# A change to a kernel

A Trainium2 kernel in raw Bass. Each change is traced through the code before it is run; then its result is given, and at the end why.

## The inputs

From the reference program:

~~~python
D_MODEL = 1024
BATCH = 1
SEQ = 256
DEPTH = 2
PLE_DIM = 256
MLA_HEADS = 8
MLA_NOPE = 64
MLA_ROPE = 32
MLA_V = 64
MLA_QK = MLA_NOPE + MLA_ROPE
MLA_Q_LORA = 384
MLA_KV_LORA = 128
ROPE_THETA = 10000.0
Q_BLOCK = 128
FNET_GROUPS = 4
GQA_Q_HEADS = 8
GQA_KV_HEADS = 2
GQA_GROUP = GQA_Q_HEADS // GQA_KV_HEADS
GQA_HEAD_DIM = 64
WINDOW = 128
WIN_BLOCK = 128
FFN_DIM = -(-8 * D_MODEL // (3 * 256)) * 256
RMS_EPS = 1e-6
IN_SPLITS = (MLA_Q_LORA, MLA_KV_LORA, MLA_ROPE,
             GQA_Q_HEADS * GQA_HEAD_DIM, GQA_KV_HEADS * GQA_HEAD_DIM, GQA_KV_HEADS * GQA_HEAD_DIM,
             D_MODEL, D_MODEL, D_MODEL)
IN_COLS = sum(IN_SPLITS)
N_HEADS = 16
HEAD_DIM = 64
ATTN_DIM = N_HEADS * HEAD_DIM
ROT_DIM = HEAD_DIM // 4
ROPE_THETA_2 = 500000.0
D_FF = 2816
FFN_RESIDUAL_WEIGHT = 0.5
N_A_LAYERS = DEPTH // 2
N_B_LAYERS = DEPTH - N_A_LAYERS
DILATION_PAIRS = ((128, 1), (512, 4), (2048, 16))
MOBA_BLOCK = 256
MOBA_TOPK = 3
MOBA_Q_CHUNK = 32
def setup_inputs(seed=0):
    out = dict(first_inputs(seed))
    for name, value in second_inputs(seed + 1).items():
        if name != "x":
            out[name + "_2"] = value
    return out
def setup_inputs(seed=0):
    import zlib
    import numpy as np
    out = dict(_drawn_inputs(seed))
    spreads = {}
    factors = {'mla_q_norm': 3.635,
     'gqa_sink': 5.743,
     'ffn1_norm_2': 8.0,
     'mix_norm_2': 8.0,
     'ffn2_norm_2': 8.0,
     'kv_norm_2': 8.0,
     'final_norm_2': 2.727}
    for name, (base, spread) in spreads.items():
        noise = np.random.default_rng([zlib.crc32(name.encode()), seed]).standard_normal(out[name].shape)
        drawn = base * np.exp(spread * noise) if base else spread * noise
        out[name] = __import__('jax').numpy.asarray(drawn.astype(out[name].dtype))
    for name, factor in factors.items():
        out[name] = (out[name] * factor).astype(out[name].dtype)
    return out
~~~

## The kernel

This version passes the check below. Parts that the changes do not touch are left out, as marked.

~~~python
import math
from collections import namedtuple
from contextlib import ExitStack
import numpy as np
import concourse.bass as bass
from concourse import mybir
P = 128
S = 256
T = S // P
D = 1024
DT = D // P
DEPTH = 2
# ... lines 13 to 15 left out
NOPE, ROPE, VD = 64, 32, 64
# ... lines 17 to 19 left out
G_HD, G_KV = 64, 2
# ... lines 21 to 34 left out
SLOTS = 3
UW = 2048
NYQ = FW // 2
FCOLS = FW + 2
BIG = 1e30
# ... lines 40 to 47 left out
U_Z, U_UQ, U_UKV, U_DFT = 0, 6, 8, 9
# ... lines 49 to 70 left out
COLUMNS = NCH - 2
# ... lines 72 to 83 left out
START_COL = D
START_POS = START_COL + DT
# ... lines 86 to 91 left out
PER_LAYER = dict(
# ... lines 93 to 95 left out
    first_hi=2, mask_abs=1, p_hi=1, p_lo=1, squared=14, inverse=14, gain_in=48, aux_in=32, silu=2 * T + COLUMNS,
    inner_hi=COLUMNS, inner_lo=COLUMNS, times=2 * COLUMNS, low_half=2 * COLUMNS, spread=T,
    h_ready=6, c_ready=2, x_ready=6, e_ready=2, merged=2,
# ... lines 99 to 141 left out
    def __init__(self, before=None, amid=None, rest=None, seam=False, rows_first=(), in_parts=None, part_there=None):
        self.before = before or (lambda t, kt: None)
        self.amid = amid or (lambda t, kt: None)
        self.rest = rest or (lambda t, kt: None)
        self.seam = seam
        self.rows_first = rows_first
        self.in_parts = in_parts
        self.part_there = part_there
AT_ONCE = Ready()
# ... lines 151 to 153 left out
        self.layer = None
        self.chunk = None
    def at(self, name, n):
        key = {"landed": "landed", "gain_in": "gain_in"}.get(name.rstrip("0123456789"), name)
        per = PER_LAYER[key]
        if self.layer is None:
            v = DEPTH * per + n
        elif n >= 0:
            v = self.layer * per + n
        else:
            assert DEPTH == 2
            v = self.layer * (per + n)
        if self.chunk is not None:
            v = v + self.chunk * PER_CHUNK[key]
        return v if key in BY_DMA else v + BASE
# ... lines 169 to 187 left out
def two_blocks(nc, A, out):
    ctx = ExitStack()
    with ctx:
# ... lines 191 to 195 left out
        raw = sb("raw", [P, SLOTS, UW])
        whi = sb("whi", [P, SLOTS, UW], F32R)
        wlo = sb("wlo", [P, SLOTS, UW], F32R)
# ... lines 199 to 201 left out
        act_hi, act_lo = both[:, :, 0, :], both[:, :, 1, :]
# ... lines 203 to 207 left out
        prob = sb("prob", [P, PROBS, T, S])
# ... lines 209 to 267 left out
        ht = h[:, :].rearrange("p (t n) -> p t n", t=T)
        junk = prob[:, :, :, :].rearrange("p a t n -> p (a t n)")
        start_in = junk[:, 0:START_WORDS]
        first_cols = start_in[:, 0:D]
        first_col = start_in[:, START_COL:START_POS]
# ... lines 273 to 289 left out
        def scale_places(w):
            flat = q2[:, 0, :] if w.layer is None else dist_at
# ... lines 292 to 294 left out
        def sem(name):
            if name not in sems:
                sems[name] = ctx.enter_context(nc.semaphore(name))
            return sems[name]
        counted = [sem(name) for name in PER_LAYER if name not in BY_DMA]
        landed = [sem(f"landed{s}") for s in range(SLOTS)]
        s_in = {n: sem(f"in_{n}") for n in ("start", "turned1", "x0", "x1", "const", "mask", "out", "out_r")}
        s_first = [sem(f"first_in{u}") for u in range(2)]
        s_setup = sem("setup")
        s_setup_g = sem("setup_g")
        s_parts = sem("parts")
        s_ident = sem("ident_ready")
        s_end_left = sem("end_left")
        s_out_half = sem("out_half")
        s_added_half = sem("added_half")
        s_row_half = sem("row_half")
        s_split_half = sem("split_half")
        s_end_added = sem("end_added")
        s_end_squared = sem("end_squared")
# ... lines 314 to 320 stand in the diff
        def unit_words(u):
            if u < U_UQ:
                c = u // 2
                return 4 * (Z_CUTS[c + 1] - Z_CUTS[c])
            if u < U_UKV:
                return 3 * (H1 * QK // 2)
            return {U_UKV: 1024, U_DFT: 2 * 3 * FCOLS}.get(u, UW)
        @blk.sync
        def _(sp):
            w = Place()
            def load(u, parts):
                sp.wait_ge(sem("lo"), w.at("lo", u - SLOTS + 1))
                assert len(parts) == 2
                for dst, src in parts:
# ... lines 335 to 338 left out
            def wide(u, name, li, k0, n0=0):
                v = u_view(raw, u, 2, D)
                load(u, [(v[:, k:k + 1, :], block(name, li, k0 + k, 1, n0, D)) for k in range(2)])
            def ffn_units(u, names, li):
                wg, wu, wd = names
                def gu(u, k0, n0):
                    v = raw[:, u % SLOTS, :].rearrange("p (k g n) -> p k g n", k=4, g=2)
                    parts = []
                    for g, name in enumerate((wg, wu)):
                        src = A[name][bass.ds(li, 1), k0 * P:(k0 + 4) * P, bass.ds(n0, CH)]
                        parts.append((v[:, :, g, :], src.rearrange("a (k p) n -> p (a k) n", p=P)))
                    load(u, parts)
                def down(u, row0):
                    v = u_view(raw, u, 2, D)
                    parts = []
                    for k in range(2):
                        src = A[wd][bass.ds(li, 1), bass.ds(row0 + k * P, P), :]
                        parts.append((v[:, k, :], src.rearrange("a p n -> p (a n)")))
                    load(u, parts)
# ... lines 358 to 373 left out
            def first_loads():
                sp.dma_start(start_in, A["start"][:, :]).then_inc(s_in["start"], 16)
                for j in range(2):
                    v = u_view(raw, j, 4, Z_CUTS[1])
# ... lines 378 to 380 left out
                sp.dma_start(ht[:, 1, :], A["second"][:, :]).then_inc(s_in["turned1"], 16)
            def row_load(t):
                sp.dma_start(xs[:, t, :], A["x"][0, t * P:(t + 1) * P, :]).then_inc(s_in[f"x{t}"], 16)
# ... lines 384 to 386 left out
            def late_load():
                sp.dma_start(cs2[:, :, :, :], A["trig2"][:, :, :].rearrange("c (t p) n -> p c t n", p=P))\
                    .then_inc(s_in["const"], 16)
            for li in range(DEPTH):
                w.layer = li
                if li == 0:
                    first_loads()
                for c in range(3):
                    n0, cols = Z_CUTS[c], Z_CUTS[c + 1] - Z_CUTS[c]
                    for j in range(2):
                        if (li, c) == (0, 0):
                            continue
                        v = u_view(raw, 2 * c + j, 4, cols)
# ... lines 400 to 407 left out
                for j in range(2):
                    cols = H1 * QK // 2
                    v = u_view(raw, U_UQ + j, 3, cols)
                    load(U_UQ + j, [(v[:, 0:2, :], block("w_uq", li, 0, 2, j * cols, cols)),
                                    (v[:, 2:3, :], block("w_uq", li, 2, 1, j * cols, cols))])
                v = u_view(raw, U_UKV, 1, D)
                load(U_UKV, [(v[:, :, n:n + 512], block("w_ukv", li, 0, 1, n, 512)) for n in (0, 512)])
                v = u_view(raw, U_DFT, 2, 3 * FCOLS)
# ... lines 416 to 456 left out
            for j in range(4):
                v = u_view(raw, u + j, 2, D)
# ... lines 459 to 464 left out
            for i in range(4):
                v = u_view(raw, u + 4 + i, 4, D // 2)
# ... lines 467 to 473 left out
            sp.dma_start(out[0, 0:P, :], ht[:, 0, :]).then_inc(s_in["out"], 16)
            sp.wait_ge(sem("result"), 2)
            sp.dma_start(out[0, P:S, 0:512], ht[:, 1, 0:512]).then_inc(s_in["out"], 16)
            sp.wait_ge(s_in["out"], 16 * T)
            sp.wait_ge(s_in["out_r"], 16)
        @blk.tensor
        def _(pe):
# ... lines 481 to 487 left out
            def unit_there(u):
                pe.wait_ge(sem("lo"), w.at("lo", u + 1))
            def unit_hi_there(u):
                pe.wait_ge(sem("hi"), w.at("hi", u + 1))
            def turn_hi_there(k):
                flags = TURN_HI2 if w.layer is None else TURN_HI1
                pe.wait_ge(sem("turn_hi"), w.at("turn_hi", flags[:k + 1].count("1")))
            def product(parts, start, stop, weights_lo=None, amid=None, rows_lo=None, rows_first=False, half=None,
                        by_turns=False):
                def by_lo_weights(last_pass):
                    if weights_lo is not None:
                        weights_lo()
                    for i, (outs, hi, lo, whs, wls) in enumerate(parts):
                        if amid is not None:
                            amid(i)
                        for o, a in zip(outs, wls):
                            last = nc.tensor.matmul(o, hi, a, start=False,
                                                    stop=last_pass and stop and i == len(parts) - 1)
                    return last
                def by_lo_rows(last_pass):
                    if rows_lo is not None:
                        rows_lo()
                    for i, (outs, hi, lo, whs, wls) in enumerate(parts):
                        for o, a in zip(outs, whs):
                            last = nc.tensor.matmul(o, lo, a, start=False,
                                                    stop=last_pass and stop and i == len(parts) - 1)
                    return last
                if by_turns:
                    for c in range(2):
                        some = parts[c * len(parts) // 2:(c + 1) * len(parts) // 2]
                        if c == 1:
                            half()
                        for i, (outs, hi, lo, whs, wls) in enumerate(some):
                            for o, a in zip(outs, whs):
                                nc.tensor.matmul(o, hi, a, start=start and c == 0 and i == 0, stop=False)
                        if c == 0:
                            rows_lo()
# ... lines 525 to 527 left out
                for i, (outs, hi, lo, whs, wls) in enumerate([] if by_turns else parts):
                    if half is not None and 2 * i == len(parts):
# ... lines 530 to 532 left out
                if rows_first:
                    if not by_turns:
                        by_lo_rows(False)
                    return by_lo_weights(True)
                by_lo_weights(False)
                return by_lo_rows(True)
            def low_weights_there(u, ready):
                if ready.in_parts == u:
                    ready.part_there()
                else:
                    unit_there(u)
            def unit_product(u, t, kt, parts, start, stop, ready=None, by_halves=False):
                ready = ready or AT_ONCE
                if t == 0:
                    if by_halves:
                        pe.wait_ge(sem("first_hi"), w.at("first_hi", u + 1))
                    elif ready.seam:
                        unit_hi_there(u)
# ... lines 551 to 561 stand in the diff
                bank = ps[:, 2 + k % 2 if bank is None else bank, :]
                for j in range(n):
                    last = nc.tensor.transpose(bank[0:rows, j * P:(j + 1) * P], src(j), ident[:, :])
                last.then_inc(sem("turn_done"), 1)
            def stay_warm(n, bank=0):
                for _ in range(n):
                    nc.tensor.transpose(ps[:, bank, 0:P], ident[:, :], ident[:, :])
            def rows(k, name, n, src=None, ahead=AHEAD_TWO, first_turned=False, rows_first=(), in_parts=None,
                     part_there=None, second_turned=False):
                src = ht if src is None else src
                turned = [first_turned, second_turned]
                def turn_half(g):
                    turned[0] = True
                    turn(k + g, lambda j: src[:, 0, (4 * g + j) * P:(4 * g + j + 1) * P], 4)
# ... lines 576 to 581 left out
                def before(t, kt):
                    if kt == 0:
                        turn_tile(t)
                    if kt % 4 == 0:
                        turn_hi_there(k + 2 * t + kt // 4)
                def amid(t, kt):
                    if kt == ahead:
                        turn_tile(1)
                        if in_parts is not None and t == 0:
                            unit_there(in_parts)
                def rest(t, kt):
                    if kt % 4 == 0:
                        was_read("turn", k + 2 * t + kt // 4)
                turn_tile.half = turn_half
                return Ready(before, amid, rest, True, rows_first, in_parts, part_there), turn_tile
            def wide_job(u, units, hf, hi, lo, ready=None, late=None):
                for j0 in range(0, units, 2):
                    for t in range(T):
                        for j in range(j0, min(j0 + 2, units)):
# ... lines 601 to 604 left out
                            vh, vl = u_view(whi, u + j, 2, D), u_view(wlo, u + j, 2, D)
# ... lines 606 to 615 left out
            def ffn(u, gu, tn, hf, ready, between=None, by_columns=False):
                def gate_up(u, gu, ready=None):
                    def tile(t, units=range(2)):
                        if 0 in units:
                            free_before("gu", gu + t)
                        for j in units:
                            vh, vl = u_view(whi, u + j, 4, 512), u_view(wlo, u + j, 4, 512)
                            last = unit_product(u + j, t, 4 * j,
                                                [([ps[:, t, :]], act_hi[:, 4 * j + k, t * P:(t + 1) * P],
                                                  act_lo[:, 4 * j + k, t * P:(t + 1) * P], [vh[:, k, :]], [vl[:, k, :]])
# ... lines 626 to 639 left out
                def columns(u, gu, first=False):
                    def split_there(buf, half):
                        return buf[:, (u + half) % SLOTS, :].rearrange("p (k g n) -> p k g n", k=4, g=2)
                    def high(half, g):
                        unit_hi_there(u + half)
                        vh = split_there(whi, half)
                        for j in range(CH // P):
                            if half == 0 and first and g == 0:
# ... lines 648 to 653 left out
                            elif half == 0 and j == 0 and not first:
# ... lines 655 to 696 left out
                def down(u, c, tiles=range(T), between=None):
# ... lines 698 to 703 left out
                    for t in tiles:
# ... lines 705 to 710 left out
                        last = product([(outs, hi[:, k, t * P:(t + 1) * P], lo[:, k, t * P:(t + 1) * P],
                                         [vh[:, k, n * 512:(n + 1) * 512] for n in range(2)],
                                         [vl[:, k, n * 512:(n + 1) * 512] for n in range(2)]) for k in range(2)],
                                       start, stop, rows_lo=between)
# ... lines 715 to 836 left out
            def layer1():
                ready = rows(TN_MIX, "h_ready", 0, ahead=AHEAD_ONE, first_turned=True, second_turned=w.layer == 0,
                             rows_first=(0, 4) if w.layer == 0 else (4,), in_parts=U_Z + 1 if w.layer else None,
# ... lines 840 to 847 left out
                for c in range(3):
                    cols = Z_CUTS[c + 1] - Z_CUTS[c]
                    for t in range(T):
# ... lines 851 to 858 left out
                        for j in range(2):
                            u = U_Z + 2 * c + j
                            vh, vl = u_view(whi, u, 4, cols), u_view(wlo, u, 4, cols)
                            last = unit_product(u, t, 4 * j,
# ... lines 863 to 865 left out
                                                by_halves=c == 0)
# ... lines 867 to 870 left out
                for j in range(2):
# ... lines 872 to 874 left out
                    for t in range(T):
# ... lines 876 to 878 left out
                        last = product([([ps[:, 4 + 2 * t, 0:cols]], co_hi[:, k, t * P:(t + 1) * P],
                                         co_lo[:, k, t * P:(t + 1) * P], [vh[:, k, :]], [vl[:, k, :]])
                                        for k in range(3)], True, True,
                                       weights_lo=(lambda: unit_there(u)) if t == 0 else None)
# ... lines 883 to 893 left out
                for t in range(T):
                    free_before("half", HF_UKV + t)
                    last = product([([ps[:, 4 + 2 * t + n, :] for n in range(2)],
# ... lines 897 to 899 left out
                                   weights_lo=(lambda: unit_there(U_UKV)) if t == 0 else None)
                    last.then_inc(sem("half_done"), 1)
                dh, dl = u_view(whi, U_DFT, 2, 3 * FCOLS), u_view(wlo, U_DFT, 2, 3 * FCOLS)
                def over_width(g, between=None):
                    for t in range(T):
# ... lines 905 to 908 left out
                        last = product([([ps[:, 4 + 2 * (hf % 2), 0:FCOLS]], act_hi[:, 2 * g + k, t * P:(t + 1) * P],
                                         act_lo[:, 2 * g + k, t * P:(t + 1) * P],
                                         [dh[:, k, 0:FCOLS]], [dl[:, k, 0:FCOLS]]) for k in range(2)], True, True,
                                       weights_lo=(lambda: unit_there(U_DFT)) if (g, t) == (0, 0) else None)
                        last.then_inc(sem("half_done"), 1)
                def over_tokens(g):
# ... lines 915 to 922 left out
                    parts = []
# ... lines 924 to 954 left out
                for i in range(H1):
                    n, odd = i // (H1 // G_KV), i % 2
                    part = slice(G_HD * odd, G_HD * (odd + 1))
# ... lines 958 to 1006 left out
                for t in range(T):
                    if t == 1:
                        was_read("half", HF_OUT)
                    last = product([([ps[:, 4 * t + n, :] for n in range(2)],
# ... lines 1011 to 1013 left out
                                   True, True, amid=(lambda i: turn_first(0) if i == 1 else None) if t == 0 else None)
# ... lines 1015 to 1066 left out
            def beside(steps, ready=None):
                first = ready or AT_ONCE
                def amid(t, kt):
                    first.amid(t, kt)
                    if (t, kt) in steps:
                        steps[t, kt]()
                return Ready(first.before, amid, first.rest, first.seam)
            def heads_here(sc):
                nonlocal tn
                heads = []
                for i in range(H2):
                    part = slice(HD2 * (i % 2), HD2 * (i % 2 + 1))
# ... lines 1079 to 1082 left out
            def value_block(c, j, t, hi, lo, steps=None):
# ... lines 1084 to 1089 left out
                def amid(k):
                    if steps and (j, t, k) in steps:
                        steps[j, t, k]()
# ... lines 1093 to 1124 left out
            def mix(heads, pair, hi, lo, steps, nth):
# ... lines 1126 to 1151 left out
                pe.wait_ge(sem("h_ready"), w.at("h_ready", hr - 1))
# ... lines 1153 to 1189 left out
        def _(act):
            w = Place()
            done = [0]
            def split(n, halves=False, ended=False):
                for _ in range(n):
# ... lines 1195 to 1204 left out
                    words = unit_words(u) if w.layer is not None else UW
                    in_two = halves or (w.layer is not None and UNITS1 <= u < UNITS1 + 2)
                    half = words // 2 if in_two else 0
                    if in_two:
                        nc.scalar.activation(whi[:, u % SLOTS, 0:half], raw[:, u % SLOTS, 0:half], ACT.Copy)\
                            .then_inc(s_split_half if ended else sem("first_hi"), 1)
# ... lines 1211 to 1213 left out
                        .then_inc(sem("hi"), 1)
                    done[0] += 1
            def turned_hi(k, dst, n=4, bank=None):
                act.wait_ge(sem("turn_done"), w.at("turn_done", k + 1))
                bank = 2 + k % 2 if bank is None else bank
                nc.scalar.activation(dst, ps[:, bank, 0:n * P].rearrange("p (j c) -> p j c", j=n),
                                     ACT.Copy).then_inc(sem("turn_hi"), 1)
            def turned_copy(k, dst, n=4, rows=P, bank=None):
                act.wait_ge(sem("turn_done"), w.at("turn_done", k + 1))
                bank = 2 + k % 2 if bank is None else bank
                nc.scalar.activation(dst, ps[0:rows, bank, 0:n * P].rearrange("p (j c) -> p j c", j=n),
                                     ACT.Copy).then_inc(sem("turn_read_a"), 1)
# ... lines 1226 to 1233 left out
            def square(n, src, scale=None):
                words = src.shape[-1]
                act.wait_ge(sem("squared"), w.at("squared", n))
                nc.scalar.activation(junk[:, 0:words], src, ACT.Square, scale=scale or float(words) ** -0.5,
                                     accum_out=stat[:, stat_of(w, n), 0:1])\
                    .then_inc(sem("squared"), 1)
            def inverse_there(n):
                act.wait_ge(sem("inverse"), w.at("inverse", n + 1))
            def ffn(gu, tn, norm, between=None):
# ... lines 1243 to 1251 left out
                def columns_hi(n):
                    act.wait_ge(sem("times"), w.at("times", nth * 2 * COLUMNS + n))
                    nc.scalar.activation(hid_hi[:, :, :], hid[:, :, :], ACT.Copy).then_inc(sem("inner_hi"), 1)
# ... lines 1255 to 1295 left out
            def exps(i, scale=None, sink_h=None, causal=False):
# ... lines 1297 to 1304 left out
                for t in range(T):
                    cols = (t + 1) * P if causal else S
                    src = prob[:, i % PROBS, t, 0:cols] if scale is None else ps[:, i % 2, t * S:t * S + cols]
                    last = nc.scalar.activation(prob[:, i % PROBS, t, 0:cols], src, ACT.Exp, bias=nm[:, t:t + 1],
                                                scale=scale or (-1.0 if causal else 1.0),
                                                accum_out=sm[:, t:t + 1])
                last.then_inc(sem("expd" if scale is None else "score_read_a"), 1)
            def probs_turned(sc, tn, causal):
# ... lines 1313 to 1318 left out
                else:
                    nc.scalar.activation(probs_place(sc, False), bank, ACT.Copy).then_inc(sem("turn_read_a"), 1)
            def pair_hi(pair, dst):
                act.wait_ge(sem("pair_done"), w.at("pair_done", pair + 1))
                src = ps[:, 3 if w.layer is None else 5 + 2 * (pair % 2), 0:S]
                nc.scalar.activation(dst, src, ACT.Copy).then_inc(sem("pair_hi"), 1)
# ... lines 1325 to 1327 left out
            def layer1():
# ... lines 1329 to 1351 left out
                def split_part(c):
# ... lines 1353 to 1357 left out
                    part = slice(c * unit_words(u) // 2, (c + 1) * unit_words(u) // 2)
                    ins = nc.scalar.activation(whi[:, u % SLOTS, part], raw[:, u % SLOTS, part], ACT.Copy)
                    if c == 1:
                        ins.then_inc(sem("hi"), 1)
# ... lines 1362 to 1407 left out
                def other(x):
# ... lines 1409 to 1415 left out
                    if x in (1, 3):
                        for t in range(T):
                            half_there(HF_GB + x - 1 + t)
                            n0 = x // 2 * (D // 2)
                            nc.scalar.activation(gate[:, t, n0:n0 + D // 2], half_bank(HF_GB + x - 1 + t),
                                                 ACT.Sigmoid, scale=scale_of(w, t)).then_inc(sem("half_read_a"), 1)
# ... lines 1422 to 1443 left out
                for gate_hf, before in ((HF_GA, ("half_read_v", 6 + 12 + 4)), (HF_GC, ("merged", 2))):
                    split(2)
                    for t in range(T):
                        half_there(gate_hf + t)
                        act.wait_ge(sem(before[0]), w.at(before[0], before[1] - 1 + t))
                        nc.scalar.activation(gate[:, t, :], half_bank(gate_hf + t, 2), ACT.Sigmoid, scale=scale_of(w, t))\
# ... lines 1450 to 1454 left out
                nc.scalar.activation(hid_hi[:, :, :], probT[:, 0, :, :], ACT.Copy).then_inc(sem("p_hi"), 1)
# ... lines 1456 to 1460 left out
                def copy_proj(t):
                    half_there(HF_PROJ + t)
                    src = ps[:, 4 * t:4 * t + 2, :].rearrange("p b n -> p (b n)")
                    nc.scalar.activation(gate[:, t, :], src, ACT.Copy).then_inc(sem("half_read_a"), 1)
                def square_half(n, hf, scale=None):
                    half_there(hf)
                    square(n, half_bank(hf, 2), scale)
# ... lines 1468 to 1492 left out
                        .then_inc(sem("half_read_a"), 1)
                def square_e(n, t):
                    act.wait_ge(sem("e_ready"), w.at("e_ready", t + 1))
                    square(n, eb[:, t, :])
                gate_e(0)
                square_e(12, 0)
                split(1)
                gate_e(1)
                turned_rows_hi(len(TURN1) + TN_MIX, (0,))
                square_e(13, 1)
                split(1)
                turned_rows_hi(len(TURN1) + TN_MIX, (1,))
                square_x(14, 0, 5)
# ... lines 1506 to 1523 stand in the diff
            act.wait_ge(s_in["x1"], 16)
            with act.Fori(0, DEPTH) as li:
                w.layer = li
                done[0] = SLOTS + 1
                layer1()
                assert done[0] == UNITS1 + SLOTS + 1, done
            w.layer = None
            done[0] = SLOTS + 1
            sq, tn, hf, gu, hv = T, 0, 0, 0, 0
            def square_tile(ready, t):
                act.wait_ge(sem("half_read_v"), w.at("half_read_v", ready + t + 1))
                square(sq + t, xs[:, t, :])
            def next_rows(again=False, dst=act_hi, was_split=False):
# ... lines 1537 to 1553 left out
            def copy_out(dst, norm, early=None, between=None):
# ... lines 1555 to 1559 left out
                for t in range(T):
                    half_there(hf + t)
                    inverse_there(norm + t)
                    nc.scalar.activation(dst[:, t, :], half_bank(hf + t, 2), ACT.Identity, scale=scale_of(w, norm + t))\
# ... lines 1564 to 1569 left out
            def copy_values(c, t, norm):
                half_there(hf + 2 * c + t)
                nc.scalar.activation(v2[:, t, c * 512:(c + 1) * 512], half_bank(hf + 2 * c + t), ACT.Identity,
                                     scale=scale_of(w, norm + t)).then_inc(sem("half_read_a"), 1)
# ... lines 1574 to 1638 left out
                    act.wait_ge(sem("squared"), w.at("squared", n))
                where = stat[:, stat_of(w, n if c == 0 else n - T), 0:1]
                nc.scalar.activation(junk[:, cols], xs[:, 1, cols], ACT.Square, scale=float(D) ** -0.5,
                                     accum_out=where).then_inc(sem("squared") if c == 0 else s_end_squared, 1)
# ... lines 1643 to 1647 left out
            act.dma_start(out[0, P:S, 512:D], ht[:, 1, 512:D]).then_inc(s_in["out_r"], 16)
        @blk.vector
        def _(dve):
# ... lines 1651 to 1657 left out
            def split(n):
                for _ in range(n):
# ... lines 1660 to 1662 left out
                    dve.wait_ge(sem("hi"), w.at("hi", u + 1))
                    words = unit_words(u) if w.layer is not None else UW
                    nc.vector.tensor_tensor(wlo[:, u % SLOTS, 0:words], raw[:, u % SLOTS, 0:words],
                                            whi[:, u % SLOTS, 0:words].bitcast(F32), ALU.subtract)\
                        .then_inc(sem("lo"), 1)
                    done[0] += 1
            def rest(dst, src, hi):
                return nc.vector.tensor_tensor(dst, src, hi.bitcast(F32), ALU.subtract)
            hi_n = [0]
            def turned_lo(k, dst, hi, n=4, bank=None):
                hi_n[0] += 1
                dve.wait_ge(sem("turn_hi"), w.at("turn_hi", hi_n[0]))
                bank = 2 + k % 2 if bank is None else bank
                rest(dst, ps[:, bank, 0:n * P].rearrange("p (j c) -> p j c", j=n), hi)\
                    .then_inc(sem("turn_read_v"), 1)
            def turned_copy(k, dst, n=4, rows=P, bank=None):
                dve.wait_ge(sem("turn_done"), w.at("turn_done", k + 1))
                bank = 2 + k % 2 if bank is None else bank
                nc.vector.tensor_copy(dst, ps[0:rows, bank, 0:n * P].rearrange("p (j c) -> p j c", j=n))\
                    .then_inc(sem("turn_read_v"), 1)
# ... lines 1683 to 1702 left out
            def ffn(gu, tn, norm, share, first=None, then=None):
# ... lines 1704 to 1720 left out
                def gate_columns():
                    add_low(1, hid, 0)
                    rows = scale_row.unsqueeze(1).to_broadcast([P, CH // P, S])
                    nc.vector.tensor_tensor(hid[:, :, :], hid[:, :, :], rows, ALU.mult).then_inc(sem("times"), 1)
# ... lines 1725 to 1729 left out
                def columns_lo():
                    dve.wait_ge(sem("inner_hi"), w.at("inner_hi", nth * COLUMNS + 1))
                    rest(hid_lo[:, :, :], hid[:, :, :], hid_hi[:, :, :]).then_inc(sem("inner_lo"), 1)
# ... lines 1733 to 1771 left out
            def shifts(i, add=None, scale=1.0, sink_h=None, causal=False):
                mx, nm, _, _, _ = soft_of(i)
                dve.wait_ge(sem("score_done"), w.at("score_done", i + 1))
                if add is None:
                    link(nc.vector.tensor_reduce(mx, ps[:, i % 2, :].rearrange("p (t n) -> p t n", t=T),
                                                 AX.X, ALU.max))
                    nc.vector.tensor_scalar(nm, mx, -scale, None, ALU.mult).then_inc(sem("shift"), 1)
# ... lines 1779 to 1813 left out
            def pair_lo(pair, dst, hi):
                dve.wait_ge(sem("pair_hi"), w.at("pair_hi", pair + 1))
                src = ps[:, 3 if w.layer is None else 5 + 2 * (pair % 2), 0:S]
                rest(dst, src, hi).then_inc(sem("pair_read_v"), 1)
            def residual(n, g, hf, t):
                scaled(n, g, ht[:, t, :], half_bank(hf, 2)).then_inc(sem("half_read_v"), 1)
# ... lines 1820 to 1823 left out
            def gained_half(n, g, hf, t, norm):
                dve.wait_ge(sem("squared"), w.at("squared", n + 1))
                dve.wait_ge(sem(f"gain_in{g % 2}"), w.at(f"gain_in{g % 2}", 16 * ((g + 1) // 2)))
                nc.vector.scalar_tensor_tensor(ht[:, t, :], half_bank(hf, 2), scale_of(w, norm), gains[:, g % 2, :],
                                               ALU.mult, ALU.mult).then_inc(sem("half_read_v"), 1)
            def add_inverse(n, hf, t):
# ... lines 1830 to 1832 left out
                nc.vector.scalar_tensor_tensor(xs[:, t, :], ht[:, t, :], stat[:, stat_of(w, n), 1:2], xs[:, t, :],
                                               ALU.mult, ALU.add).then_inc(sem("x_ready"), 1)
            def norm_x(g, t, ready):
                dve.wait_ge(sem("x_ready"), w.at("x_ready", ready))
                gained(g, ht[:, t, :], xs[:, t, :]).then_inc(sem("h_ready"), 1)
            def layer1():
# ... lines 1839 to 1849 left out
                def rotate_keys():
# ... lines 1851 to 1866 left out
                    nc.vector.tensor_tensor(kfull[:, :, :, NOPE + r:QK], c_.to_broadcast(full),
                                            d.to_broadcast(full), ALU.add).then_inc(sem("k_ready"), 1)
# ... lines 1869 to 1900 left out
                def split_part(c):
                    u = done[0]
                    dve.wait_ge(sem("hi"), w.at("hi", u + 1))
                    half = unit_words(u) // 2
                    part = (slice(None), u % SLOTS, slice(c * half, (c + 1) * half))
                    ins = rest(wlo[part], raw[part], whi[part])
                    if c == 1:
                        ins.then_inc(sem("lo"), 1)
                        done[0] += 1
                def absolute_distances():
                    nc.vector.scalar_tensor_tensor(mask[:, :, :], mask[:, :, :], -1.0, mask[:, :, :],
                                                   ALU.mult, ALU.max).then_inc(sem("mask_abs"), 1)
# ... lines 1913 to 2031 left out
                rest(hid_lo[:, :, :], probT[:, 0, :, :], hid_hi[:, :, :]).then_inc(sem("p_lo"), 1)
                add_branch(0, HF_GC, HF_BC, "h_ready")
                turned_rows_lo(TN_MERGE, 0)
                assert done[0] == U_OUT + 1
                dve.wait_ge(sem("hi"), w.at("hi", U_OUT + 2))
                kept = [(slice(None), (U_OUT + 1) % SLOTS, slice(c * UW // 2, (c + 1) * UW // 2)) for c in range(2)]
                rest(wlo[kept[0]], raw[kept[0]], whi[kept[0]]).then_inc(sem("out_lo"), 1)
                add_branch(1, HF_GC + 1, HF_BC + 1, "h_ready")
                rest(wlo[kept[1]], raw[kept[1]], whi[kept[1]]).then_inc(sem("lo"), 1)
# ... lines 2041 to 2065 left out
                def embed(t):
                    _, name, k = w.read("half", HF_PG + t)
                    dve.wait_ge(sem(name), w.at(name, k))
                    nc.vector.tensor_tensor(eb[:, t, :], eb[:, t, :], gate[:, t, :], ALU.mult)\
                        .then_inc(sem("e_ready"), 1)
                def embed_rows(t, cols=D):
                    dve.wait_ge(sem("e_ready"), w.at("e_ready", t + 1))
                    nc.vector.tensor_tensor(eg[:, t, 0:cols], eb[:, t, 0:cols], row_next[:, 0:cols], ALU.mult)\
                        .then_inc(sem("v_link"), 1)
                    links[0] += 1
                def next_row(n, t):
# ... lines 2077 to 2080 left out
                    nc.vector.scalar_tensor_tensor(ht[:, t, :], eg[:, t, :], stat[:, stat_of(w, n), 1:2], xg[:, t, :],
                                                   ALU.mult, ALU.add).then_inc(sem("h_ready"), 1)
# ... lines 2083 to 2091 left out
                nc.vector.tensor_tensor(row_next[:, :], gains[:, 0, :], gains[:, 1, :], ALU.mult)\
# ... lines 2093 to 2101 left out
                dve.wait_ge(sem("hi"), w.at("hi", u + 1))
                kept = [(slice(None), u % SLOTS, slice(c * UW // 2, (c + 1) * UW // 2)) for c in range(2)]
                rest(wlo[kept[0]], raw[kept[0]], whi[kept[0]]).then_inc(sem("seam_lo"), 1)
# ... lines 2105 to 2109 left out
                rest(wlo[kept[1]], raw[kept[1]], whi[kept[1]]).then_inc(sem("lo"), 1)
                done[0] += 1
                add_embedded(12, 0)
                turned_rows_lo(len(TURN1) + TN_MIX, 1)
                u = done[0]
                assert u == UNITS1 + 2
                dve.wait_ge(sem("hi"), w.at("hi", u + 1))
                kept = [(slice(None), u % SLOTS, slice(c * UW // 2, (c + 1) * UW // 2)) for c in range(2)]
                rest(wlo[kept[0]], raw[kept[0]], whi[kept[0]]).then_inc(sem("second_lo"), 1)
                add_embedded(13, 1)
                rest(wlo[kept[1]], raw[kept[1]], whi[kept[1]]).then_inc(sem("lo"), 1)
                done[0] += 1
            def turn_of(i):
                return TN_HEAD + i if w.layer is not None else head_turns[i]
            half_hi = 0
# ... lines 2125 to 2153 stand in the diff
                n_parts[0] += 1
            dve.wait_ge(s_posk, 16)
            for src, dst in ((posk[:, :], ki), (posq, posi)):
                parts(nc.vector.tensor_scalar(dst[:, 0, :], src, 12, None, ALU.arith_shift_right))
                parts(nc.vector.tensor_scalar(dst[:, 1, :], src, 4095, None, ALU.bitwise_and))
            dve.wait_ge(s_parts, n_parts[0])
            parts(nc.vector.tensor_copy(kf, ki))
            parts(nc.vector.tensor_copy(posf[:, 1:3, :], posi[:, :, :]))
            assert n_parts[0] == PART_STEPS
            split(1)
            with dve.Fori(0, DEPTH) as li:
                w.layer = li
                done[0], links[0], hi_n[0] = SLOTS, 0, 2 * T
# ... lines 2167 to 2169 left out
                assert hi_n[0] == PER_LAYER["turn_hi"] + 2 * T, hi_n
            w.layer = None
            done[0], links[0], hi_n[0] = SLOTS, 0, 2 * T
            n, tn, hf, gu = T, 0, 0, 0
            head_turns = {}
            def norm_tile(t, added=None):
# ... lines 2176 to 2178 left out
                gained(n // 2, ht[:, t, :], xs[:, t, :]).then_inc(sem("h_ready"), 1)
            def add_tile(t, scale):
                half_there(hf + t)
                if scale is None:
                    nc.vector.tensor_tensor(xs[:, t, :], xs[:, t, :], half_bank(hf + t, 2), ALU.add)\
                        .then_inc(sem("half_read_v"), 1)
                else:
                    nc.vector.scalar_tensor_tensor(xs[:, t, :], half_bank(hf + t, 2), fold[:, t:t + 1], xs[:, t, :],
                                                   ALU.mult, ALU.add).then_inc(sem("half_read_v"), 1)
            def first_tile_by_halves(nth):
                for c in range(2):
                    cols = slice(c * 512, (c + 1) * 512)
# ... lines 2191 to 2202 left out
                    nc.vector.tensor_tensor(ht[:, 0, cols], xs[:, 0, cols], gains[:, g % 2, cols], ALU.mult)\
                        .then_inc(s_row_half if c == 0 else sem("h_ready"), 1)
            def split_half(c):
# ... lines 2206 to 2209 left out
                    dve.wait_ge(sem("hi"), w.at("hi", u + 1))
                cols = slice(c * UW // 2, (c + 1) * UW // 2)
                ins = nc.vector.tensor_tensor(wlo[:, u % SLOTS, cols], raw[:, u % SLOTS, cols],
                                              whi[:, u % SLOTS, cols].bitcast(F32), ALU.subtract)
                if c == 1:
                    ins.then_inc(sem("lo"), 1)
# ... lines 2216 to 2218 left out
            def add_and_norm(scale=None, lo=act_lo, hi=act_hi):
                nonlocal n, tn, hf
                if scale is None:
# ... lines 2222 to 2225 left out
                add_tile(1, scale)
# ... lines 2227 to 2245 left out
            def attend(sc, mask_n):
                nonlocal tn
                dve.wait_ge(s_in["mask"], 16 * mask_n)
# ... lines 2249 to 2296 left out
            scaled(n, n // 2, ht[:, 0, :], xs[:, 0, :]).then_inc(sem("result"), 1)
            g = n // 2
            for c, there in ((0, s_end_left), (1, None)):
# ... lines 2300 to 2302 left out
                else:
                    dve.wait_ge(there, 1)
                nc.vector.scalar_tensor_tensor(xs[:, 1, cols], ps[:, 6 + c, :], fold[:, 1:2], xs[:, 1, cols],
                                               ALU.mult, ALU.add).then_inc(s_end_added, 1)
# ... lines 2307 to 2314 left out
        def _(pool):
# ... lines 2316 to 2322 left out
                pool.wait_ge(sem("squared"), w.at("squared", n + 1))
# ... lines 2324 to 2332 left out
            def rotate(src, dst, c, s, n_heads, half, ready, at=0, multiplied=None):
                tiles = src[0].shape[1]
                words = tiles * n_heads * half
# ... lines 2336 to 2354 left out
            def distances():
                n_parts = [PART_STEPS]
                def parts(ins):
# ... lines 2358 to 2374 left out
            def layer1(li):
# ... lines 2376 to 2404 left out
                for i in range(H1):
                    if i >= 2:
                        pool.wait_ge(sem("score_read_v"), w.at("score_read_v", i - 1))
                    nc.gpsimd.tensor_tensor(alibi[:, i % 2], mask[:, :, :],
                                            slopes[:, i:i + 1].unsqueeze(2).to_broadcast([P, T, S]),
                                            ALU.mult).then_inc(sem("alibi"), 1)
# ... lines 2411 to 2450 left out
            pool.wait_ge(s_in["start"], 16)
            words = T * (ROPE // 2)
# ... lines 2453 to 2505 left out
            def load_mask(k):
                pool.dma_start(mask[:, :, :], A["masks"][k, :, :].rearrange("(t p) n -> p t n", p=P))\
                    .then_inc(s_in["mask"], 16)
            pool.wait_ge(s_in["const"], 16)
# ... lines 2510 to 2524 left out
            pool.wait_ge(sem("squared"), w.at("squared", n + 2))
# ... lines 2526 to 2531 left out
def host_constants():
# ... lines 2533 to 2550 left out
    first = np.where(count > 0, np.log(np.maximum(count, 1)) * HD2 ** 0.5, -BIG)
# ... lines 2552 to 2558 left out
def device_arrays(inputs):
# ... lines 2560 to 2576 left out
    first_col = arrays["gains"][0].reshape(DT, P).T
# ... lines 2578 to 2599 left out
~~~

## The check

Each version is built for the chip and then run in the instruction-level simulator with its race detector on. The run must end, and the outputs must be finite and agree with the reference within bounds. A version can fail by a data race, a semaphore race, a deadlock, NaN or inf, wrong values, a read of memory that it has not written, or a refusal by the build. The simulator fills memory that was never written with NaN and refuses most reads of bytes that still belong to an earlier tile.

## Change 1, to the kernel above

~~~diff
--- before.py
+++ after.py
@@ -314,7 +314,7 @@
         s_end_gained = sem("end_gained")
         s_end_result = sem("end_result")
         s_posk = sem("posk_in")
-        s_turned = sem("first_turned")
+        s_first_lo = sem("first_lo")
         blk = ctx.enter_context(nc.Block())
         def u_view(buf, u, kts, cols):
             return buf[:, u % SLOTS, 0:kts * cols].rearrange("p (k n) -> p k n", k=kts)
@@ -551,11 +551,21 @@
                     else:
                         unit_there(u)
                 ready.before(t, kt)
+                at_opening = w.layer == 0 and t == 0 and by_halves
+                def low_there():
+                    if at_opening:
+                        pe.wait_ge(s_first_lo, u + 1)
+                    else:
+                        low_weights_there(u, ready)
+                def amid(i):
+                    if at_opening and 2 * i == len(parts):
+                        unit_there(u)
+                    ready.amid(t, kt + i)
                 return product(parts, start, stop,
-                               weights_lo=(lambda: low_weights_there(u, ready)) if t == 0 and ready.seam else None,
-                               amid=lambda i: ready.amid(t, kt + i), rows_lo=lambda: ready.rest(t, kt), rows_first=kt in ready.rows_first and t == 0,
+                               weights_lo=low_there if t == 0 and ready.seam else None,
+                               amid=amid, rows_lo=lambda: ready.rest(t, kt), rows_first=kt in ready.rows_first and t == 0,
                                half=(lambda: unit_hi_there(u)) if t == 0 and by_halves else None,
-                               by_turns=w.layer == 0 and t == 0 and by_halves)
+                               by_turns=at_opening)
             def turn(k, src, n, rows=P, bank=None):
                 if bank is None:
                     free_before("turn", k)
@@ -1506,18 +1516,24 @@
                 split(1)
             at_start = True
             w.layer = 0
-            def first_hi(t):
-                for g, (there, n) in enumerate(((s_turned, t + 1), (sem("h_ready"), w.at("h_ready", t + 1)))):
-                    act.wait_ge(there, n)
-                    nc.scalar.activation(act_hi[:, 4 * g:4 * g + 4, t * P:(t + 1) * P],
-                                         ht[:, t, g * 512:(g + 1) * 512].rearrange("p (j c) -> p j c", j=4),
-                                         ACT.Copy).then_inc(sem("turn_hi"), 1)
-            first_hi(0)
+            def first_hi(t, g):
+                act.wait_ge(s_in[("start", "turned1")[t]], 16)
+                for j in range(4 * g, 4 * g + 4):
+                    from_host = first_cols if t == 0 else ht[:, 1, :]
+                    last = nc.scalar.activation(act_hi[:, j, t * P:(t + 1) * P], from_host[:, j * P:(j + 1) * P],
+                                                ACT.Identity, scale=first_col[:, j:j + 1])
+                last.then_inc(sem("turn_hi"), 1)
+            first_hi(0, 0)
             split(1, True)
+            act.wait_ge(sem("h_ready"), w.at("h_ready", 1))
+            nc.scalar.activation(act_hi[:, 4:8, 0:P], ht[:, 0, 512:D].rearrange("p (j c) -> p j c", j=4), ACT.Copy)\
+                .then_inc(sem("turn_hi"), 1)
             split(1, True)
-            first_hi(1)
+            first_hi(1, 0)
+            first_hi(1, 1)
             split(1)
             act.wait_ge(s_in["x0"], 16)
+            act.wait_ge(sem("turn_read_v"), w.at("turn_read_v", 1))
             square(0, xs[:, 0, :])
             at_start = False
             split(1)
@@ -2125,29 +2141,39 @@
             w.layer = 0
             for s in counted[1::2]:
                 dve.sem_inc(s, BASE)
-            def first_rows(t):
-                first = [ht[:, t, g * 512:(g + 1) * 512].rearrange("p (j c) -> p j c", j=4) for g in range(2)]
-                dve.wait_ge(s_in[("start", "turned1")[t]], 16)
-                for g, done_part in enumerate((s_turned, sem("h_ready"))):
-                    src = first[g] if t else first_cols[:, g * 512:(g + 1) * 512].rearrange("p (j c) -> p j c", j=4)
-                    cols = first_col[:, 4 * g:4 * g + 4].unsqueeze(2).to_broadcast([P, 4, P])
-                    nc.vector.tensor_tensor(first[g], src, cols, ALU.mult).then_inc(done_part, 1)
-                for g in range(2):
-                    hi_n[0] += 1
-                    dve.wait_ge(sem("turn_hi"), w.at("turn_hi", hi_n[0]))
-                    rest(act_lo[:, 4 * g:4 * g + 4, t * P:(t + 1) * P], first[g],
-                         act_hi[:, 4 * g:4 * g + 4, t * P:(t + 1) * P]).then_inc(sem("turn_read_v"), 1)
-            first_rows(0)
+            def first_rows_lo(t, g):
+                hi_n[0] += 1
+                dve.wait_ge(sem("turn_hi"), w.at("turn_hi", hi_n[0]))
+                from_host = first_cols if t == 0 else ht[:, 1, :]
+                for j in range(4 * g, 4 * g + 4):
+                    part = (slice(None), j, slice(t * P, (t + 1) * P))
+                    last = nc.vector.scalar_tensor_tensor(act_lo[part], from_host[:, j * P:(j + 1) * P],
+                                                          first_col[:, j:j + 1], act_hi[part].bitcast(F32),
+                                                          ALU.mult, ALU.subtract)
+                    if (t, j) == (1, 4):
+                        last.then_inc(sem("h_ready"), 1)
+                last.then_inc(sem("turn_read_v"), 1)
             def first_lo(u):
-                for words, there in ((slice(0, UW // 2), "first_hi"), (slice(UW // 2, UW), "hi")):
-                    dve.wait_ge(sem(there), w.at(there, u + 1))
-                    last = nc.vector.tensor_tensor(wlo[:, u, words], raw[:, u, words],
-                                                   whi[:, u, words].bitcast(F32), ALU.subtract)
-                last.then_inc(sem("lo"), 1)
+                dve.wait_ge(sem("first_hi"), w.at("first_hi", u + 1))
+                part = (slice(None), u, slice(0, UW // 2))
+                rest(wlo[part], raw[part], whi[part]).then_inc(s_first_lo, 1)
+                dve.wait_ge(sem("hi"), w.at("hi", u + 1))
+                part = (slice(None), u, slice(UW // 2, UW))
+                rest(wlo[part], raw[part], whi[part]).then_inc(sem("lo"), 1)
                 done[0] += 1
+            dve.wait_ge(s_in["start"], 16)
+            scaled_row = ht[:, 0, 512:D].rearrange("p (j c) -> p j c", j=4)
+            nc.vector.tensor_tensor(scaled_row, first_cols[:, 512:D].rearrange("p (j c) -> p j c", j=4),
+                                    first_col[:, 4:8].unsqueeze(2).to_broadcast([P, 4, P]), ALU.mult)\
+                .then_inc(sem("h_ready"), 1)
+            first_rows_lo(0, 0)
             first_lo(0)
+            hi_n[0] += 1
+            dve.wait_ge(sem("turn_hi"), w.at("turn_hi", hi_n[0]))
+            rest(act_lo[:, 4:8, 0:P], scaled_row, act_hi[:, 4:8, 0:P]).then_inc(sem("turn_read_v"), 1)
             first_lo(1)
-            first_rows(1)
+            first_rows_lo(1, 0)
+            first_rows_lo(1, 1)
             n_parts = [0]
             def parts(ins):
                 ins.then_inc(s_parts, 1)
~~~

### Trace

1. The hunks in order.
   - Semaphore `s_turned` goes and `s_first_lo` comes, so the count is unchanged.
   - `unit_product` gets `at_opening`, a `low_there` that waits on `s_first_lo`, and an `amid` that waits for `lo` at the middle part.
   - On ScalarE, `first_hi(t, g)` scales straight from `first_cols` or `ht[:, 1]` into `act_hi`. Second half of tile 0 still comes from `ht[:, 0, 512:D]`. A wait on `turn_read_v` precedes `square(0, ...)`.
   - On VectorE, `first_rows` becomes `scaled_row`, `first_rows_lo` and a `rest`. `first_lo` increments `s_first_lo` after half a unit.

2. Is there a cycle at the opening?
   - ScalarE: `start` 16, four activations, turn_hi 1; split unit 0; h_ready 1, then turn_hi 2; split unit 1; `turned1`, then turn_hi 3 and 4; split unit 2; `x0`; turn_read_v 1.
   - VectorE: `start`, `scaled_row`, h_ready 1; turn_hi 1, then turn_read_v 1; first_hi 1, s_first_lo 1, hi 1, lo 1; turn_hi 2, then turn_read_v 2; the same for unit 1; turn_hi 3 and 4, then turn_read_v 3 and 4.
   - h_ready 1 precedes every VectorE wait on ScalarE, and each later wait names something ScalarE issues without needing a later VectorE step. No cycle.

3. Do the totals match? turn_hi was 2 per tile, 4 in all, and is now 1+1+1+1. turn_read_v is 1+1+2 = 4. h_ready was one per tile; now it is `scaled_row` and `(t, j) == (1, 4)`, so 2. `hi_n` ends at 1+1+2 = 4, which equals the `2 * T` set at the loop. `done[0]` rises as before. The (1, 4) instruction is not the last one of its call (j=7), so no instruction carries two increments.

4. `act_hi` readiness: four activations cover j = 4g..4g+3, and only the last increments turn_hi. The Trainium skill's page on TensorE says that ScalarE and VectorE are strict FIFO, and an increment on an engine instruction fires at its completion, so the first three blocks are written when j=3 signals. The same holds for the four `act_lo` writes.

5. VectorE's own read-after-write on `scaled_row`: it writes `ht[:, 0, 512:D]` and a later `rest` reads it. The skill's VectorE page warns that the drain does not make this safe without a semaphore. Here the chain is h_ready 1, the ScalarE wait `w.at("h_ready", 1)`, turn_hi 2, and VectorE waiting for `hi_n` = 2. That orders it.

6. Words no longer written: `ht[:, 0, 0:512]` used to receive the scaled half and now gets nothing, and `ht[:, 1, :]` stays unscaled. Who reads them? In layer 0 `rows` is built with `first_turned=True, second_turned=w.layer == 0`, so TensorE transposes neither tile. Both new consumers of `ht[:, 1]` apply `first_col`. Later printed users of `ht` write a tile first (`norm_x`, `residual`, `gained_half`). No stale reader is printed.

7. Scratch overlap: `first_cols` is `junk[:, 0:1024]`, and `square(0, xs[:, 0, :])` writes `junk[:, 0:1024]`. VectorE reads those words in `scaled_row` and in `first_rows_lo(0, 0)`. The old protection was h_ready 2 inside `first_hi(1)`, which is gone. The new line `act.wait_ge(sem("turn_read_v"), w.at("turn_read_v", 1))` waits for j=3 of `first_rows_lo(0, 0)`, the last VectorE read of `first_cols`; `scaled_row` is earlier on that FIFO. ScalarE's own reads end at turn_hi 1, which VectorE awaits before `first_rows_lo(0, 0)`, so the same wait covers them too.

8. `first_col` is `junk[:, 1024:1032]`, read as late as `first_rows_lo(1, 1)`. The square of 1024 words stops at 1023. Printed writers further into `prob` are the exponentials, which follow scores. Those follow tile-1 products, which need turn_read_v 4 through `was_read`. The reads are finished by then.

9. TensorE at unit 0, kt 0, t 0: four parts, view `[P, 4, 512]`, so parts 0 and 1 lie in words 0..1023 and parts 2 and 3 in 1024..2047. `rows_first=(0, 4)` sends both opening calls to `by_lo_weights(True)`. `low_there` waits `s_first_lo` ≥ 1; parts 0 and 1 read `wlo` words 0..1023, which `first_lo(0)` wrote before that increment. At i = 2, `2 * i == len(parts)` calls `unit_there(0)`, lo ≥ 1, after words 1024..2047. Unit 1 waits for 2 on each. t = 1 comes after t = 0 in the queue, with lo already seen if both j are done per tile, and per unit `lo` was waited at t = 0.

10. Can `s_first_lo` be met by different increments? Only VectorE increments it, once for u=0 and once for u=1, in FIFO order, and it starts at 0. The waits for 1 and 2 are unambiguous.

11. `act_lo` at the opening: `rows_lo()` runs in turn c == 0 and calls `ready.rest(0, kt)`, so it waits for turn_read_v of turn 0 (kt 0) or 1 (kt 4). Those are the increments after `act_lo` j 0..3 and 4..7. The low-row matmuls of this branch are left out, but `rest` still fires at the same spot.

12. The BASE increments: VectorE adds BASE to `counted[1::2]`. Formerly ScalarE's first turn_hi came after `s_turned`, hence after those; now it may precede them. Which half holds turn_hi is left out. A wait for BASE + n is met by BASE and n increments, but a further turn_hi increment could stand in for a BASE that has not landed. ScalarE is the only printed source of the n, and its second comes only after its wait for h_ready 1, so likely the same increments meet each wait.

13. Early h_ready 2 at j=4: ScalarE's wait on it was removed, and the reads of j 5..7 remain pending. A writer of `ht` let in by it would race, but printed writers of `ht` are on VectorE itself, behind waits that follow the tile-1 products of step 8. Nothing printed fires on it.

14. Operand legality: `scale=first_col[:, j:j+1]` is a `[P, 1]` fp32 pointer, and `scale_of` is passed the same way with `ACT.Identity`. `scalar_tensor_tensor` takes two SBUF tensors and one pointer scalar, all starting at partition 0, so no quadrants differ. `(x * col) - hi` is the remainder of the same product; one fp32 rounding each way leaves the split sound. `bitcast(F32)` on `act_hi` is as in `rest`.

15. Weighing: every removed wait has a replacement. The riskiest access is `square(0, ...)` over `first_cols`, closed by the turn_read_v 1 wait; next is the half-unit read of `wlo`, closed by `s_first_lo` and `unit_there` at i = 2. The residual doubt is the order of the turn_hi increment against its BASE increment, and unseen waiters on h_ready. The forecast is a pass.

Verdict before the run: it passes the check (chance of passing: 81 in 100).

### Result

The version passed the check.

## Why change 1 passed

A near version failed with a data race:

~~~text
RaceCondition: Single-core race (core 0)
WRITE(prob) without proper synchronization with prior op READ(prob) which is DVE instruction #2, but this WRITE is only synchronized with DVE instructions through #1.
Prior Instruction I-9660 : DVE TensorScalarPtr wait:S[turn_hi]>=2 out=[dt.float32r@act_set+256:[[4096, 128], [1, 128]]] in=[dt.float32@prob_set:[[1536, 128], [1, 128]], dt.float32@prob_set+1024:[[1536, 128], [1, 1]], dt.float32@act_set:[[4096, 128], [1, 128]]] op0=AluOpType.mult reverse0=False op1=AluOpType.subtract reverse1=False apply_transpose=False is_tensor_scalar_addr=False is_scalar_tensor_tensor=True is_tensor_tensor_scan=False negate_second_output=False 
[cut]
~~~

From that version to this one:

~~~diff
--- before.py
+++ after.py
@@ -1534,4 +1534,5 @@
             split(1)
             act.wait_ge(s_in["x0"], 16)
+            act.wait_ge(sem("turn_read_v"), w.at("turn_read_v", 1))
             square(0, xs[:, 0, :])
             at_start = False
~~~

The easiest place to break was the scratch alias. `first_cols` is `junk[:, 0:D]`, and `square(0, xs[:, 0, :])` writes `junk[:, 0:words]`, the same 1024 words. The change makes VectorE read `first_cols` again in `first_rows_lo(0, 0)`, after `scaled_row` has already signalled `h_ready`. ScalarE's wait on `h_ready` 1 therefore covers only VectorE's first compute instruction.

The near version lacks only `act.wait_ge(sem("turn_read_v"), w.at("turn_read_v", 1))`. Its message names a READ(prob) as DVE instruction #2, with the WRITE synchronized only through #1. I-9660 reads `prob_set`, takes its scalar at `prob_set+1024` and waits for `turn_hi`, which fits `first_rows_lo(0, 0)` at j = 0. The writer's line is cut; it is likely `square(0, ...)`.

In this version that wait is met only when the j = 3 instruction, the last VectorE reader of `first_cols`, completes. VectorE is strict FIFO by the skill page, so j = 0 to 2 are covered too. `first_col` starts at word 1024, past the square's output.

The rule comes from the message and the code: a writer on another engine must be ordered after the last read of the aliased bytes, here by a wait on the increment of the instruction that makes that read.

On a chip. No chip run of this version is shown, and a pass in the simulator leaves that open.

The trace in hindsight. Step 7 decided it: it found the alias and the closing `turn_read_v` wait.

Step 7 is false in "The old protection was h_ready 2 inside `first_hi(1)`, which is gone". In the old code both reads of `first_cols` ended at the increment to `h_ready` 1, which `first_hi(0)` already awaited. A wait for 1 still stands, but it now covers only `scaled_row`.

Step 13 is false in "printed writers of `ht` are on VectorE itself": `sp.dma_start(ht[:, 1, :], A["second"][:, :])` also writes it, before the reads.

Step 9's width of 512 rests on unprinted `Z_CUTS`; steps 8 and 11 rest on left-out `was_read`, and step 12 on the unprinted split of the BASE increments. The pass settles the doubts about BASE and `h_ready` for the simulator only.

To carry over. When a change makes an engine read a staging area again after its old completion signal, check that whoever reuses those bytes waits on the new last reader, not on the old signal.
